# A change to a kernel

A Trainium2 kernel in raw Bass. Each change is traced through the code before it is run; then its result is given, and at the end why.

## The inputs

From the reference program:

~~~python
D_MODEL = 1024
BATCH = 1
SEQ = 256
DEPTH = 2
N_MIXERS = 2
DIFF_HEAD_DIM = 64
DIFF_HEADS = D_MODEL // (2 * DIFF_HEAD_DIM)
MOBA_HEAD_DIM = 64
MOBA_HEADS = D_MODEL // MOBA_HEAD_DIM
MOBA_BLOCK = 256
MOBA_TOPK = 3
Q_BLOCK = 128
MOBA_Q_CHUNK = 16
D_FF = 2816
N_EXPERTS = 8
TOP_K_EXPERTS = 2
D_EXPERT = 3584
NORM_EPS = 1e-6
SUBLN_EPS = 1e-5
N_DIFF_LAYERS = (DEPTH + 1) // 2
N_MOBA_LAYERS = DEPTH // 2
kernel_name = 'hybrid_diffattn_moba_moe_trunk'
_drawn_inputs = setup_inputs
def setup_inputs(seed: int = 0) -> dict:
    key = jax.random.key(seed)
    ks = jax.random.split(key, 18)
    D = D_MODEL
    nrm = jax.random.normal
    return {
        'x': nrm(ks[0], (BATCH, SEQ, D), jnp.float32),
        'norm_mix': 1.0 + 0.02 * nrm(ks[1], (DEPTH, D), jnp.float32),
        'norm_ffn': 1.0 + 0.02 * nrm(ks[2], (DEPTH, D), jnp.float32),
        'diff_w_qkv': nrm(ks[3], (N_DIFF_LAYERS, D, 3 * D), jnp.float32) * D ** -0.5,
        'diff_w_o': nrm(ks[4], (N_DIFF_LAYERS, D, D), jnp.float32) * D ** -0.5,
        'diff_lambda': 0.1 * nrm(ks[5], (N_DIFF_LAYERS, 4, DIFF_HEAD_DIM), jnp.float32),
        'diff_subln': 1.0 + 0.02 * nrm(ks[6], (N_DIFF_LAYERS, 2 * DIFF_HEAD_DIM), jnp.float32),
        'moba_w_qkv': nrm(ks[7], (N_MOBA_LAYERS, D, 3 * D), jnp.float32) * D ** -0.5,
        'moba_w_o': nrm(ks[8], (N_MOBA_LAYERS, D, D), jnp.float32) * D ** -0.5,
        'ffn_w_gate': nrm(ks[9], (N_DIFF_LAYERS, D, D_FF), jnp.float32) * D ** -0.5,
        'ffn_w_up': nrm(ks[10], (N_DIFF_LAYERS, D, D_FF), jnp.float32) * D ** -0.5,
        'ffn_w_down': nrm(ks[11], (N_DIFF_LAYERS, D_FF, D), jnp.float32) * D_FF ** -0.5,
        'moe_router': nrm(ks[12], (N_MOBA_LAYERS, D, N_EXPERTS), jnp.float32) * D ** -0.5,
        'moe_w_gate': nrm(ks[13], (N_MOBA_LAYERS, N_EXPERTS, D, D_EXPERT), jnp.float32) * D ** -0.5,
        'moe_w_up': nrm(ks[14], (N_MOBA_LAYERS, N_EXPERTS, D, D_EXPERT), jnp.float32) * D ** -0.5,
        'moe_w_down': nrm(ks[15], (N_MOBA_LAYERS, N_EXPERTS, D_EXPERT, D), jnp.float32) * D_EXPERT ** -0.5,
        'final_norm': 1.0 + 0.02 * nrm(ks[16], (D,), jnp.float32),
    }
def setup_inputs(seed=0):
    import zlib
    import numpy as np
    out = dict(_drawn_inputs(seed))
    spreads = {}
    factors = {}
    for name, (base, spread) in spreads.items():
        noise = np.random.default_rng([zlib.crc32(name.encode()), seed]).standard_normal(out[name].shape)
        drawn = base * np.exp(spread * noise) if base else spread * noise
        out[name] = __import__('jax').numpy.asarray(drawn.astype(out[name].dtype))
    for name, factor in factors.items():
        out[name] = (out[name] * factor).astype(out[name].dtype)
    return out
~~~

## The kernel

This version passes the check below. Parts that the changes do not touch are left out, as marked.

~~~python
import math
from contextlib import ExitStack
import numpy as np
import concourse.bass as bass
from concourse import mybir
F32 = mybir.dt.float32
F32R = mybir.dt.float32r
I32 = mybir.dt.int32
U32 = mybir.dt.uint32
ALU = mybir.AluOpType
ACT = mybir.ActivationFunctionType
AX = mybir.AxisListType
P = 128
GROUP = 512
RING = 7
# ... lines 16 to 18 left out
GS = 8
SLOT = GS * GROUP
BIG = 1e30
def trunk(nc, x, norm_mix, norm_ffn, diff_w_qkv, diff_w_o, diff_lambda, diff_subln, moba_w_qkv, moba_w_o,
          ffn_w_gate, ffn_w_up, ffn_w_down, moe_router, moe_w_gate, moe_w_up, moe_w_down, final_norm, out):
    _, T, D = x.shape
    TB = T // P
    KD = D // P
    FF = ffn_w_gate.shape[2]
    E, DE = moe_w_gate.shape[1], moe_w_gate.shape[3]
    W = 512
    NF = -(-FF // W)
    NE = DE // W
    FBW = W // P
# ... lines 33 to 45 left out
    QKV = [("qk", 0), ("v", 0), ("qk", 1), ("qk", 2), ("v", 1), ("qk", 3)]
# ... lines 47 to 49 left out
    for layer, (wqkv, wo) in enumerate(((diff_w_qkv, diff_w_o), (moba_w_qkv, moba_w_o))):
        first_slot["qkv", layer] = len(slots)
        for kind, j in QKV:
# ... lines 53 to 56 left out
        if layer == 0:
            first_slot["ffn", 0] = len(slots)
            width = [min(W, FF - c * W) for c in range(NF)]
# ... lines 60 to 69 left out
    NS = len(slots)
    paired = [s for s in range(NS) if len(slots[s][0].shape) == 4]
    full_at = [16 * sum(2 if b in paired else 1 for b in range(s % RING, s + 1, RING)) for s in range(NS)]
    first_group = [sum(g for _, g in slots[:s]) for s in range(NS + 1)]
    NG = first_group[NS]
# ... lines 75 to 93 left out
    item_slots = [("gate", 0, 1, 0), ("up", 0, 1, 0)]
# ... lines 95 to 98 left out
    item_slot = {key: j for j, key in enumerate(item_slots)}
    PAIRED = [(0, 1)] + [(c, 2) for c in range(1, NE, 2)]
    IS = len(item_slots)
    AHEAD_SLOTS = 2
    SHIFT = IS - AHEAD_SLOTS
    assert NE % 2
    IG = GS * IS
    KINDS = "sbsbsbs"
    LAST = len(KINDS)
# ... lines 108 to 126 stand in the diff
    with ExitStack() as ctx:
        def sb(name, shape, dt=F32, stack=ctx):
            return stack.enter_context(nc.sbuf_tensor(name, shape, dt))
        def sem(name):
            return ctx.enter_context(nc.semaphore(name))
        ring, wlo = [], []
        for slot in range(RING):
            raw = ExitStack()
            ring.append(sb(f"ring{slot}", [P, SLOT], F32, raw))
# ... lines 136 to 138 left out
        ahead = [sb("ahead0", [P, SLOT], F32, early)]
# ... lines 140 to 142 left out
        items = ExitStack()
# ... lines 144 to 149 left out
        items = ExitStack()
# ... lines 151 to 156 left out
        ident = sb("ident", [P, P])
        ones = sb("ones", [P, P])
        before = sb("before", [P, P])
# ... lines 160 to 192 left out
        hidT = sb("hidT", [P, FBW, T])
        early = ExitStack()
        ahead.append(sb("ahead1", [P, SLOT], F32, early))
        gain = ahead[1][:, 0:D]
        early.close()
        hhi = sb("hhi", [P, FBW, T], F32R)
        hlo = sb("hlo", [P, FBW, T], F32R)
        ihi = sb("ihi", [P, KD, P], F32R)
        ilo = sb("ilo", [P, KD, P], F32R)
        few_in = resT[:, KD - 2:KD, :].rearrange("p c (k t) -> p (c k) t", t=FEW)
        diagonals = sb("diagonals", [P, 2, 2, TB, P])
        spare = diagonals[:, :, :, :, :].rearrange("p w a b n -> p (w a b n)")
# ... lines 205 to 211 stand in the diff
        rs_of_slot = sb("rs_of_slot", [P, 1])
        ident_r = sb("ident_r", [P, P], F32R)
        rt_parts = sb("rt_parts", [P, KD, 2 * E], F32R)
        top = sb("top", [P, TB, E])
        top_at = sb("top_at", [P, TB, E], U32)
        logitT = sb("logitT", [2 * E, T])
# ... lines 218 to 221 left out
        key = sb("key", [P, E])
# ... lines 223 to 254 left out
        psA = ctx.enter_context(nc.psum_tensor("psA", [P, 2, W], F32))
        psB = ctx.enter_context(nc.psum_tensor("psB", [P, 2, W], F32))
        psY = ctx.enter_context(nc.psum_tensor("psY", [P, 4, W], F32))
# ... lines 258 to 263 left out
        slot_full = [sem(f"slot_full{r}") for r in range(RING)]
        piece_full = [[sem(f"piece_full{a}_{k}") for k in range(FBW - 1)] for a in range(2)]
        ahead_full = [sem(f"ahead_full{a}") for a in range(AHEAD_SLOTS)]
        hi_done = sem("hi_done")
        lo_done = sem("lo_done")
        group_used = sem("group_used")
# ... lines 270 to 322 left out
        logit_mm = sem("logit_mm")
# ... lines 324 to 329 left out
        pick_set = sem("pick_set")
        gather_mm = sem("gather_mm")
        ihi_done = sem("ihi_done")
        ilo_done = sem("ilo_done")
        rs_set = sem("rs_set")
        normed_set = sem("normed_set")
# ... lines 336 to 338 left out
        picks_set = sem("picks_set")
# ... lines 340 to 342 left out
        spread_T_mm = sem("spread_T_mm")
        spread_T_set = sem("spread_T_set")
# ... lines 345 to 351 left out
        m_silu = sem("m_silu")
        m_hid = sem("m_hid")
        m_hidT = sem("m_hidT")
        m_hhi = sem("m_hhi")
# ... lines 356 to 376 left out
        def blocks(t, first, n):
            return t[:, first:first + n, :].rearrange("p k t -> p (k t)")
# ... lines 379 to 390 left out
        def part_of(t, s, g, size=1):
# ... lines 392 to 409 left out
        def out_row(tb):
            return blocks(resT, tb * KD // TB, KD // TB)
        def n_items(eng):
            eng.wait_ge(table_set, 1)
            return eng.value_load(extra[0:1, 0:1], min_val=0, max_val=MAX_ITEMS - E) + E
        def is_ahead(i, j):
            return isinstance(i, int) and i == 0 and RING <= j < RING + AHEAD_SLOTS
        def ring_at(i, j):
# ... lines 418 to 430 stand in the diff
            return not isinstance(i, int) or i >= LAST or i in FEW_AT
        def few_before(i):
            return sum(1 for a in FEW_AT if a < i)
        def split_at(i, m):
            return used_at(i - few_before(i), m)
        def hi_free(i, m):
            if m < HL:
                return used_at(0, GS * (RING + 1)) if i == BIG_AT[0] else used_at(i - 2, IG + m + 2 - HL)
            return used_at(i, m + 2 - HL)
# ... lines 440 to 445 left out
        def y_parts(i):
            if few(i):
                return [blocks(resT, 4, 2)]
            return [out_row(0)[:, half * W:(half + 1) * W] for half in range(2)]
        def scatters(i):
            if not isinstance(i, int) or i >= LAST:
                return {SCATTER_AT[a]: (i - 1, 2 * a, 2 * a + 2) for a in range(2)}
            if not i or i in BIG_AT:
                return {}
            return {SCATTER_AT[a]: (i - 2 + a // 2, a % 2 * 2, a % 2 * 2 + 2) for a in range(4)}
        def scattered(i):
# ... lines 457 to 464 stand in the diff
            return ap.rearrange("q (g p) -> q g p", p=P)
        def rows_of(i):
            return FEW if few(i) else P
        ATTN = [1, 4]
        TURNS = {0: 0, 1: 4, 4: 8}
        GAIN_ROW = (0, 2 * KD, KD, 3 * KD)
        NORM_OF = {0: 0, 2: 1, 3: 2}
# ... lines 472 to 490 left out
        def _(sp):
            for tb in range(TB):
                sp.dma_start(rowbuf[:, tb, :], x[0, tb * P:(tb + 1) * P, :]).then_inc(x_in[tb], 16)
            for s, (src, groups) in enumerate(slots):
                if s == 2:
                    sp.dma_start(lam, diff_lambda[0].partition_broadcast(P)).then_inc(lam_in, 16)
                    sp.dma_start(rt[:, :, :], moe_router[0].rearrange("(k p) e -> p k e", p=P)).then_inc(router_in, 16)
                if s >= RING:
                    sp.wait_ge(group_used, first_group[s - RING + 1])
                dst = ring[s % RING][:, 0:groups * GROUP]
                if s in paired:
                    dst = dst.rearrange("p (k a n) -> p k a n", a=2, n=T)
                    first = 0
                    if s == 0:
                        for j in range(3):
                            ks = slice(2 * j, 2 * j + 2)
                            for a in range(2):
                                sp.dma_start(dst[:, ks, a, :], src[:, ks, a, :]).then_inc(head_in[j], 16)
                        first = 6
                    for a in range(2):
                        sp.dma_start(dst[:, first:, a, :], src[:, first:, a, :]).then_inc(slot_full[s % RING], 16)
                else:
                    dst = dst.rearrange("p (k n) -> p k n", n=src.shape[2])
# ... lines 514 to 557 stand in the diff
                e = sp.value_load(extra[0:1, 1 + i:2 + i], min_val=0, max_val=E - 1)
                item(i, e)
            n = n_items(sp)
            with sp.Fori(LAST, n) as i:
                e = sp.value_load(extra[0:1, bass.ds(i + 1, 1)], min_val=0, max_val=E - 1)
                item(i, e)
            sp.dma_start(gain, final_norm.partition_broadcast(P)).then_inc(gain_in, 16)
            for tb in range(TB):
                sp.wait_ge(out_rows, tb + 1)
                sp.dma_start(out[0, tb * P:(tb + 1) * P, W:D], out_row(tb)[:, W:D]).then_inc(stored, 16)
            sp.wait_ge(stored, 16 * 2 * TB)
        @block.scalar
        def _(act):
            split = [0]
            def split_to(n):
                n = min(-(-n // lo_piece(n)) * lo_piece(n), NG)
                while split[0] < n:
                    m, size = split[0], hi_piece(split[0])
# ... lines 576 to 578 left out
                    elif s == 0 or g == 0:
                        act.wait_ge(slot_full[s % RING], full_at[s])
                    if m >= HL:
                        act.wait_ge(group_used, m + size - HL)
                    nc.scalar.copy(hi_of(m, size), part_of(ring, s, g, size)).then_inc(hi_done, size)
                    split[0] += size
            def squares(b, q):
# ... lines 586 to 591 left out
                part = raw_sq[q if b == 0 else min(q, 1)]
                nc.scalar.activation(part, blocks(resT, 2 * q, 2), ACT.Square, scale=D ** -0.5).then_inc(sq_done, 1)
            def normed_hi(b, q):
# ... lines 595 to 598 left out
                for a in range(2):
                    col = GAIN_ROW[NORM_OF[b]] + 2 * q + a
                    ins = nc.scalar.activation(xhi[:, 2 * q + a, :], raw_block(b, q)[:, a * T:(a + 1) * T], ACT.Copy,
                                               scale=gain_cols[:, col:col + 1])
                ins.then_inc(xhi_done, 1)
            def heads_hi(b, first, last):
                for q in range(first, last):
                    bank = turned(b, q)
                    act.wait_ge(turn_done, TURNS[b] + q + 1)
                    if b == 1:
                        ins = nc.scalar.activation(blocks(xhi, 2 * q, 2), bank, ACT.Copy,
                                                   scale=gain_cols[:, 4 * KD:4 * KD + 1])
# ... lines 611 to 665 left out
            for layer in range(2):
# ... lines 667 to 722 left out
                for c in range(NF):
# ... lines 724 to 727 left out
                    last = down_slot[c - 1] if 0 < c < NF - 1 else up_slot[c]
# ... lines 729 to 741 left out
            nc.scalar.copy(rt_parts[:, :, 0:E], rt[:, :, :]).then_inc(rt_split, 1)
            nc.scalar.copy(ident_r[:, :], ident[:, :])
            nc.scalar.copy(count[:, 0, :], ones[:, :])
            nc.scalar.copy(count[:, 1, :], before[:, :]).then_inc(count_set, 1)
            def item_split(i, first, last):
                for m in range(first, last, 2):
                    j, g = m // GS, m % GS
                    if g == 0:
                        act.wait_ge(slot_full[ring_at(i, j)], slot_landed(i, j))
                    act.wait_ge(group_used, hi_free(i, m))
                    nc.scalar.copy(hi_of(NG + m, 2), item_part(ring, j, g, 2)).then_inc(hi_done, 2)
            def gather_hi(i, q):
                act.wait_ge(gather_mm, 2 * i + (q + 1))
                for a in range(4):
                    k, col = 4 * q + a, GAIN_ROW[3] + 4 * q + a
                    if isinstance(i, int) and i == 0:
                        to, at = few_in[:, k, :], first_bank(q)[:, a * P:a * P + FEW]
                    elif few(i):
                        to, at = few_in[:, k, :], slot_bank(1)[:, a * P + q * FEW:a * P + (q + 1) * FEW]
                    else:
                        to, at = ihi[:, k, :], slot_bank(q)[:, a * P:(a + 1) * P]
                    ins = nc.scalar.activation(to, at, ACT.Copy, scale=gain_cols[:, col:col + 1])
                ins.then_inc(ihi_done, 1)
            def gather_few_rows(i):
                if few(i):
                    act.wait_ge(few_rows_mm, few_at(i))
                    nc.scalar.copy(few_rows_of, slot_bank(0)).then_inc(few_rows_set, 1)
# ... lines 769 to 779 stand in the diff
                n = TB * half + tb
                act.wait_ge(rowT_mm, n + 1)
                if n >= 2:
                    act.wait_ge(sq_done, 4 * 3 + n - 1)
                nc.scalar.activation(raw_sq[n % 2], row_bank(half, tb), ACT.Square, scale=D ** -0.5,
                                     accum_out=ssq[:, half, tb:tb + 1]).then_inc(sq_done, 1)
            split_to(NG)
# ... lines 787 to 795 left out
            act.wait_ge(logit_mm, 1)
            nc.scalar.copy(logitT[:, :], psA[0:2 * E, 0, 0:T]).then_inc(logitT_out, 1)
            act.wait_ge(rowT_mm, TB)
            nc.scalar.copy(rowbuf[:, :, 0:W], psY[:, 0:TB, :]).then_inc(rows_set, 1)
# ... lines 800 to 803 left out
            nc.scalar.copy(pos[:, TB, :], psB[:, 0, 0:E]).then_inc(pos_set, 1)
            act.wait_ge(pick_set, TB)
            nc.scalar.copy(pos[:, 0:TB, :], psA[:, 0, 0:TB * E].rearrange("p (b e) -> p b e", e=E)).then_inc(pos_set, 1)
            for q in range(2):
                gather_hi(0, q)
            def result(i):
                act.wait_ge(group_used, used_at(i, IG))
                if not isinstance(i, int) or i >= 2:
                    act.wait_ge(scatter_mm, scattered(i))
                parts = y_parts(i)
                for half, part in enumerate(parts):
                    nc.scalar.copy(part, psY[:, 0 if few(i) else half, :]).then_inc(y_out, 2 // len(parts))
            def few_rows(i):
# ... lines 817 to 840 stand in the diff
                if not few(i + 1):
                    item_split(i + 1, AHEAD // 2, AHEAD)
            def expert(i):
                done = AHEAD
                for j in range(IS):
                    stop = min(GS * (j + 1) + AHEAD + 2, IG)
# ... lines 847 to 852 left out
                    if j in GATE_END:
                        act.wait_ge(group_used, used_at(i, GS * (j + 1)))
                        c, wide = GATE_END[j]
                        for d in range(c, c + wide):
                            nc.scalar.activation(in_blocks(hid_of(d)), by_block(psA[:, half_of(d), :]), ACT.Silu).then_inc(m_silu, 1)
# ... lines 858 to 868 left out
            for part, (half, tb) in enumerate(PARTS):
                act.wait_ge(scatter_mm, 4 * n + (part - 3))
                nc.scalar.activation((rowbuf[:, 1, :] if tb else squares_of)[:, half * W:(half + 1) * W], sum_bank(half, tb),
                                     ACT.Square, scale=D ** -0.5, accum_out=ssq[:, half, tb:tb + 1]).then_inc(ssq_done, 1)
            for tb in range(TB):
                act.wait_ge(rstd_done, tb + 1)
                act.wait_ge(out_gained, PARTS.index((0, tb)) + 1)
                part = out_row(tb)[:, 0:W]
# ... lines 877 to 1081 left out
        def _(dve):
# ... lines 1083 to 1365 left out
            for tb in range(TB):
                nc.vector.tensor_scalar(pick[:, tb, :].rearrange("p (a n) -> p a n", a=2), repeat(slotno[:, 0:FEW], 1, 2),
                                        psA[:, 0, tb * E:tb * E + 1], f(member[:, tb, 0:1]),
                                        ALU.is_equal, ALU.mult).then_inc(pick_set, 1)
# ... lines 1370 to 1373 left out
            def gather_lo(i, q, bank):
                dve.wait_ge(ihi_done, 2 * i + (q + 1))
                for a in range(4):
                    k, col = 4 * q + a, GAIN_ROW[3] + 4 * q + a
                    nc.vector.scalar_tensor_tensor(
                        out=ilo[:, k, :], in0=bank[:, a * P:(a + 1) * P], scalar=gain_cols[:, col:col + 1],
                        in1=f(ihi[:, k, :]), op0=ALU.mult, op1=ALU.subtract).then_inc(ilo_done, 1)
            def hidden_lo(i, c):
                dve.wait_ge(m_hhi, i * NE + (c + 1))
                nc.vector.tensor_tensor(hlo[:, :, place_of(c)], psB[:, half_of(c), :].rearrange("p (b t) -> p b t", t=P),
                                        f(hhi[:, :, place_of(c)]), ALU.subtract).then_inc(m_hlo, 1)
            def add_rows(i, first, last):
                for part in range(first, last):
                    half, tb = PARTS[part]
                    dve.wait_ge(scatter_mm, 4 * i + (part + 1))
                    r = rowbuf[:, tb, half * W:(half + 1) * W]
                    nc.vector.tensor_tensor(r, slot_bank(half), r, ALU.add).then_inc(add_done, 1)
# ... lines 1391 to 1407 stand in the diff
                    item_halve(i + 1, 0, AHEAD // 2)
                    item_halve(i + 1, AHEAD // 2, AHEAD - 2, 2)
            def expert(i):
                gather_lo(i, 1, slot_bank(1))
                item_halve(i, AHEAD - 2, AHEAD, 2)
                done = AHEAD
                for j in range(IS):
                    stop = min(GS * (j + 1) + AHEAD, IG)
# ... lines 1416 to 1419 left out
                    if j in UP_END:
                        dve.wait_ge(group_used, used_at(i, GS * (j + 1)))
                        c, wide = UP_END[j]
                        for d in range(c, c + wide):
                            dve.wait_ge(m_silu, i * NE + (d + 1))
                            nc.vector.tensor_tensor(in_blocks(hid_of(d)), by_block(psB[:, half_of(d), :]), in_blocks(hid_of(d)),
                                                    ALU.mult).then_inc(m_hid, 1)
# ... lines 1427 to 1435 left out
            for half, tb in PARTS:
                dve.wait_ge(scatter_mm, 4 * n + (PARTS.index((1, tb)) - 3))
                dve.wait_ge(ssq_done, PARTS.index((half, tb)) + 1)
                cs = slice(half * W, (half + 1) * W)
                nc.vector.tensor_tensor(out_row(tb)[:, cs], sum_bank(half, tb), gain[:, cs], ALU.mult).then_inc(out_gained, 1)
            for tb in range(TB):
                dve.wait_ge(rstd_done, tb + 1)
                dve.wait_ge(out_gained, PARTS.index((1, tb)) + 1)
                part = out_row(tb)[:, W:D]
                nc.vector.tensor_scalar(part, part, rstd[:, 1, tb:tb + 1], None, ALU.mult).then_inc(out_rows, 1)
        @block.tensor
        def _(pe):
            mm = nc.tensor.matmul
# ... lines 1449 to 1713 left out
            def gather_rows(i, q):
                if q == 0:
                    pe.wait_ge(normed_set, 1)
                    pe.wait_ge(picks_set, i)
                    if not isinstance(i, int) or i >= 3:
                        pe.wait_ge(add_done, scattered(i - 1))
                if few(i):
                    if q == 0:
                        for tb in range(TB):
                            for half in range(2):
                                ins = mm(slot_bank(0)[half * FEW:(half + 1) * FEW, :], pick[:, tb, 0:FEW],
                                         normed[:, tb, half * W:(half + 1) * W], start=tb == 0, stop=tb == TB - 1)
                        ins.then_inc(few_rows_mm, 1)
                    else:
                        pe.wait_ge(few_rows_set, few_at(i))
                        for a in range(4):
                            ins = nc.tensor.transpose(slot_bank(1)[:, a * P:(a + 1) * P], few_rows_of[:, a * P:(a + 1) * P],
                                                      ident[:, :])
                        ins.then_inc(gather_mm, 2)
                else:
                    for tb in range(TB):
                        for k in range(4 * q, 4 * q + 4):
                            ins = mm(slot_bank(q)[:, (k % 4) * P:(k % 4 + 1) * P], normed[:, tb, k * P:(k + 1) * P], pick[:, tb, :],
                                     start=tb == 0 and k % 4 == 0, stop=tb == TB - 1, skip_group_check=True)
                    ins.then_inc(gather_mm, 1)
            def spread_T():
                pe.wait_ge(diagonals_set, 1)
                for what in range(2):
                    for a in range(2):
                        for tb in range(TB):
                            at = (a * TB + tb) * P
                            ins = mm(psY[:, 2 + what, at:at + P], ones[:, :], diagonals[:, what, a, tb, :], start=True, stop=True)
                ins.then_inc(spread_T_mm, 1)
            def scatter(i, first, last):
# ... lines 1748 to 1751 left out
                for half, tb in PARTS[first:last]:
                    cs = slice(tb * P, (tb + 1) * P)
                    if few(i):
                        rows = slice(half * FEW, (half + 1) * FEW)
                        s_, y = spread[rows, cs], y_parts(i)[0][rows, :]
                    else:
                        s_, y = spread[:, cs], y_parts(i)[half]
                    mm(slot_bank(half), s_, y, start=True, stop=True).then_inc(scatter_mm, 1)
            def hidden_turn(i, c):
                pe.wait_ge(m_hid, i * NE + (c + 1))
# ... lines 1762 to 1817 stand in the diff
                    pe.wait_ge(m_silu, i * NE + c)
                if kind == "up" and c and part == 0:
                    pe.wait_ge(m_hlo, hlo_at(i, c - 1))
                if kind == "down" and c == 0:
                    pe.wait_ge(y_out, 2 * i)
                if kind == "down":
                    pe.wait_ge(m_hlo, hlo_at(i, c))
                for g in range(GS):
                    m = GS * j + g
# ... lines 1827 to 1836 left out
                    else:
# ... lines 1838 to 1840 left out
                        ps = (psA if kind == "gate" else psB)[:, half, :]
                        ins = three(ps, ihi[:, k, :], ilo[:, k, :], wh, wl, k == 0, k == KD - 1)
                    if g % 2:
                        ins.then_inc(group_used, 2)
# ... lines 1845 to 1850 left out
            for tb in range(TB):
                ins = mm(psB[:, 1, 0:1], pick[:, tb, :], rstd[:, 0, tb:tb + 1], start=tb == 0, stop=tb == TB - 1)
            ins.then_inc(norm_mm, 1)
            def expert(i):
                for j in range(IS):
                    item_slot_products(i, j)
                    for c in TURN_AFTER.get(j, []):
                        hidden_turn(i, c)
            def start_sum(i, half, tb):
# ... lines 1860 to 1885 stand in the diff
                else:
                    expert(i)
            n = n_items(pe)
            with pe.Fori(LAST, n) as i:
                few_rows(i)
            pe.wait_ge(spread_set, n)
            pe.wait_ge(y_out, 2 * n)
            for half, tb in PARTS:
                rows = slice(half * FEW, (half + 1) * FEW)
                mm(sum_bank(half, tb), spread[rows, tb * P:(tb + 1) * P], y_parts(n - 1)[0][rows, :], start=False, stop=True,
                   skip_group_check=True).then_inc(scatter_mm, 1)
_INS = ["x", "norm_mix", "norm_ffn", "diff_w_qkv", "diff_w_o", "diff_lambda", "diff_subln", "moba_w_qkv", "moba_w_o",
        "ffn_w_gate", "ffn_w_up", "ffn_w_down", "moe_router", "moe_w_gate", "moe_w_up", "moe_w_down", "final_norm"]
def kernel(**inputs):
# ... lines 1900 to 1903 left out
    for name in _INS:
        a = np.ascontiguousarray(inputs[name])
        arrays[f"in_{name}"] = a
        args.append(nc.dram_tensor(f"in_{name}", a.shape, mybir.dt.from_np(a.dtype), kind="ExternalInput").ap())
    args.append(nc.dram_tensor("out", inputs["x"].shape, F32, kind="ExternalOutput").ap())
    trunk(nc, *args)
    return run_bass_kernel_spmd(nc, [arrays], core_ids=[0]).results[0]["out"]
~~~

## The check

Each version is built for the chip and then run in the instruction-level simulator with its race detector on. The run must end, and the outputs must be finite and agree with the reference within bounds. A version can fail by a data race, a semaphore race, a deadlock, NaN or inf, wrong values, a read of memory that it has not written, or a refusal by the build. The simulator fills memory that was never written with NaN and refuses most reads of bytes that still belong to an earlier tile.

## Change 1, to the kernel above

~~~diff
--- before.py
+++ after.py
@@ -108,19 +108,67 @@
     FEW = P // 2
     BIG_AT = [i for i in range(LAST) if KINDS[i] == "b"]
     FEW_AT = [i for i in range(E) if i not in BIG_AT]
-    FEW_HALF = W // 2
+    UNITS_OF = [(0, 3), (3, 4)]
+    few_slots = []
+    for u, (c, n) in enumerate(UNITS_OF):
+        few_slots += [(kind, u, part) for kind in ("gate", "up") for part in range(n)]
+    for u, (c, n) in enumerate(UNITS_OF):
+        few_slots += [("down", u, part) for part in range(n)]
+    few_slot = {key: j for j, key in enumerate(few_slots)}
+    FEW_END = [[few_slot[kind, u, n - 1] + 1 for u, (c, n) in enumerate(UNITS_OF)] for kind in ("gate", "up")]
+    FEW_TURN = {few_slot["gate", 1, 0]: 0, few_slot["down", 0, 0]: 1}
+    assert len(few_slots) == IS and sum(n for c, n in UNITS_OF) == NE
     MAX_ITEMS = E + 5
-    END_GATHER = [item_slot["gate", 5, 2, 0], item_slot["down", 3, 1, 0]]
-    SUM_AT = {item_slot["gate", 5, 2, 1]: (1, 0), item_slot["up", 5, 2, 0]: (0, 1), item_slot["up", 5, 2, 1]: (1, 1),
-              item_slot["down", 4, 1, 0]: (0, 0)}
+    END_GATHER = [few_slot["down", 0, 1], few_slot["down", 0, 2]]
+    SUM_AT = {few_slot["up", 1, 1]: (1, 0), few_slot["up", 1, 2]: (0, 0), few_slot["up", 1, 3]: (0, 1),
+              few_slot["down", 1, 0]: (1, 1)}
     BIG_GATHER = [GS * (IS - 2), GS * (IS - 1) + 2]
-    FEW_GATHER = [GS * (IS - 3), GS * (IS - 2)]
     GATE_END = {item_slot["gate", c, wide, wide - 1]: (c, wide) for c, wide in PAIRED}
     UP_END = {item_slot["up", c, wide, wide - 1]: (c, wide) for c, wide in PAIRED}
     TURN_AFTER = {item_slot["gate", 1, 2, 0]: [0], item_slot["down", 0, 1, 0]: [1, 2]}
     TURN_AFTER.update({item_slot["down", c - 2, 1, 0]: [c] for c in range(3, NE)})
-    SPREAD_AT = item_slot["gate", 5, 2, 0]
-    SCATTER_AT = [item_slot[kind, c, 2, 0] for c in (3, 5) for kind in ("gate", "up")]
+    SPREAD_AT = few_slot["up", 1, 3]
+    SCATTER_AT = [few_slot[at] for at in (("gate", 1, 0), ("gate", 1, 2), ("up", 1, 2), ("up", 1, 3))]
+    def row_parts(u, part):
+        n, at, parts = UNITS_OF[u][1], 0, []
+        while at < GS:
+            k, q = divmod(GS * part + at, n)
+            size = min(n - q, GS - at)
+            parts.append((k, q, size, at))
+            at += size
+        return parts
+    def row_runs(u, part):
+        n, runs = UNITS_OF[u][1], []
+        for k, q, size, at in row_parts(u, part):
+            if size == n and runs and runs[-1][3] == n:
+                runs[-1][1] += 1
+            else:
+                runs.append([k, 1, q, size, at])
+        return runs
+    def column_parts(u, part):
+        n, parts = UNITS_OF[u][1], []
+        width = n * W // 2
+        for k, q, size, at in row_parts(u, part):
+            edges = {q * W, (q + size) * W} | {x for half in range(2) for b in range(2)
+                                               for x in [half * width + b * W] if q * W < x < (q + size) * W}
+            edges = sorted(edges)
+            here = []
+            for a, b in zip(edges, edges[1:]):
+                half, col = divmod(a, width)
+                here.append((k, col // W, half, col % W, b - a, at * W + a - q * W))
+            parts += sorted(here)
+        return parts
+    def down_rows(u, part):
+        n = UNITS_OF[u][1]
+        return [divmod(FBW * part + a, 2 * n) for a in range(FBW)]
+    def down_runs(u, part):
+        runs = []
+        for a, (half, g) in enumerate(down_rows(u, part)):
+            if runs and runs[-1][0] == half:
+                runs[-1][2] += 1
+            else:
+                runs.append([half, g, 1, a])
+        return runs
     assert LAST == E - 1 and FEW_AT[0] == 0 and len(FEW_AT) == 5
     assert IS % RING == 0 and IG % HL == 0 and all(g == GS for _, g in slots[-RING:])
     assert NG % 4 == 0 and all(g % 4 == 0 for _, g in slots)
@@ -205,7 +253,8 @@
         few_rows_of = spare[:, 0:W]
         spread = spare[:, W:W + T]
         squares_of = sb("squares_of", [P, D])
-        few_hid = squares_of[:, :].rearrange("p (c k t) -> p c k t", k=FBW, t=P)
+        few_hid = [squares_of[:, 0:6 * P].rearrange("p (k t) -> p k t", t=P),
+                   hidT[:, :, :].rearrange("p b (a t) -> p (b a) t", t=P)]
         pick = sb("pick", [P, TB, P])
         pickT = sb("pickT", [P, T], F32R)
         sum_parts = sb("sum_parts", [2 * E, E])
@@ -418,13 +467,23 @@
             if not isinstance(i, int) or i:
                 return (NS + SHIFT + j) % RING
             return (NS + (j if j < RING else j - AHEAD_SLOTS)) % RING
+        def transfers(i, j):
+            if not few(i):
+                return 1
+            kind, u, part = few_slots[j]
+            if kind == "down":
+                return 1 if not isinstance(i, int) and j >= IS - 2 else len(down_runs(u, part))
+            return len(row_runs(u, part))
         def slot_landed(i, j):
             r = ring_at(i, j)
             last = max(s for s in range(NS) if s % RING == r)
-            if isinstance(i, int) and i == 0:
-                return full_at[last] + 16 * ((j if j < RING else j - AHEAD_SLOTS) // RING + 1)
-            in_first = sum(1 for n in range(SHIFT) if (NS + n) % RING == r)
-            return (i - 1) * (16 * IS // RING) + full_at[last] + 16 * (in_first + j // RING + 1)
+            static = i if isinstance(i, int) else LAST
+            n = sum(transfers(a, b) for a in range(static) for b in range(IS) if ring_at(a, b) == r and not is_ahead(a, b))
+            n += sum(transfers(i, b) for b in range(j + 1) if ring_at(i, b) == r and not is_ahead(i, b))
+            if isinstance(i, int):
+                return full_at[last] + 16 * n
+            each = sum(transfers(i, b) for b in range(IS) if ring_at(i, b) == r)
+            return (i - (LAST - 1)) * (16 * each) + (full_at[last] + 16 * (n - each))
         def used_at(i, m):
             return i * IG + (NG + m)
         def few(i):
@@ -457,8 +516,12 @@
             return 4 * (i - 1 if isinstance(i, int) and i in BIG_AT else i)
         def sum_bank(half, tb):
             return psY[:, 1 + half, :] if tb else psA[:, half, :]
-        def few_act(n):
-            return blocks(hidT, n % 2 * 2, 2)[:, 0:PAIRED[n][1] * FEW_HALF]
+        def few_wide(u):
+            return UNITS_OF[u][1] * W // 2
+        def few_cols(ps, u):
+            return ps[:, :, :].rearrange("p b n -> p (b n)")[:, 0:few_wide(u)]
+        def few_act(u):
+            return hidT[:, :, :].rearrange("p b n -> p (b n)")[:, 0:few_wide(u)]
         def by_block(ap):
             return ap.rearrange("q (p g) -> q g p", p=P)
         def in_blocks(ap):
@@ -514,44 +577,59 @@
                     sp.dma_start(dst, src).then_inc(slot_full[s % RING], 16)
             used_past = sp.alloc_register("used_past")
             sp.reg_mov(used_past, NG + GS * (1 - RING))
-            def load(i, j, dst, src):
-                if is_ahead(i, j):
-                    sp.dma_start(dst, src).then_inc(ahead_full[j - RING], 16)
-                    return
-                sp.wait_ge(group_used, used_past)
-                sp.dma_start(dst, src).then_inc(slot_full[ring_at(i, j)], 16)
-                sp.reg_add(used_past, used_past, GS)
-            def load_pieces(i, j, dst, src):
-                sp.wait_ge(group_used, used_past)
-                for k in range(FBW):
-                    landed = piece_full[j - IS + 2][k] if k < FBW - 1 else slot_full[ring_at(i, j)]
-                    sp.dma_start(dst[:, k * D:(k + 1) * D], src[:, k * D:(k + 1) * D]).then_inc(landed, 16)
-                sp.reg_add(used_past, used_past, GS)
-            def item(i, e):
+            def big_item(i, e):
                 for j, (kind, c, wide, part) in enumerate(item_slots):
-                    first = isinstance(i, int) and i == 0
-                    if first and j == RING:
-                        sp.wait_ge(group_used, NG)
-                    if first and j == RING + 1:
-                        sp.wait_ge(logit_mm, 1)
-                    if first and j == 2 * RING + AHEAD_SLOTS:
-                        sp.reg_add(used_past, used_past, GS * AHEAD_SLOTS)
                     if kind == "down":
-                        src = moe_w_down[0][e, c * W:(c + 1) * W, :]
-                        if few(i) and c == 0:
-                            src = src.rearrange("(h p g) n -> p h (g n)", p=P, g=2)
-                        else:
-                            src = src.rearrange("(p g) n -> p (g n)", p=P)
+                        src = moe_w_down[0][e, c * W:(c + 1) * W, :].rearrange("(p g) n -> p (g n)", p=P)
                     else:
                         w, rows = moe_w_gate if kind == "gate" else moe_w_up, D // wide
                         src = w[0][e, part * rows:(part + 1) * rows, c * W:(c + wide) * W].rearrange("(k p) n -> p k n", p=P)
-                    dst = (ahead[j - RING] if is_ahead(i, j) else ring[ring_at(i, j)])[:, :]
+                    dst = ring[ring_at(i, j)][:, :]
                     if len(src.shape) == 3:
                         dst = dst.rearrange("p (k n) -> p k n", n=src.shape[2])
-                    if j >= IS - 2 and not isinstance(i, int):
-                        load_pieces(i, j, dst, src)
+                    sp.wait_ge(group_used, used_past)
+                    sp.dma_start(dst, src).then_inc(slot_full[ring_at(i, j)], 16)
+                    sp.reg_add(used_past, used_past, GS)
+            def few_columns(e, kind, u, part, dst, landed):
+                c, n = UNITS_OF[u]
+                w = moe_w_gate if kind == "gate" else moe_w_up
+                src = w[0][e, :, c * W:(c + n) * W].rearrange("(k p) n -> p k n", p=P)
+                for k, rows, q, size, at in row_runs(u, part):
+                    to = dst[:, at * W:(at + rows * size) * W].rearrange("p (k n) -> p k n", k=rows)
+                    sp.dma_start(to, src[:, k:k + rows, q * W:(q + size) * W]).then_inc(landed, 16)
+            def few_down(e, u, part, half):
+                c, n = UNITS_OF[u]
+                first = c * W + half * few_wide(u)
+                return moe_w_down[0][e, first:first + few_wide(u), :].rearrange("(p g) n -> p (g n)", p=P)
+            def few_item(i, e):
+                for j, (kind, u, part) in enumerate(few_slots):
+                    if isinstance(i, int) and i == 0 and j == RING:
+                        sp.wait_ge(group_used, NG)
+                    if isinstance(i, int) and i == 0 and j == RING + 1:
+                        sp.wait_ge(logit_mm, 1)
+                    if isinstance(i, int) and i == 0 and j == 2 * RING + AHEAD_SLOTS:
+                        sp.reg_add(used_past, used_past, GS * AHEAD_SLOTS)
+                    if is_ahead(i, j):
+                        few_columns(e, kind, u, part, ahead[j - RING], ahead_full[j - RING])
+                        continue
+                    dst, landed = ring[ring_at(i, j)], slot_full[ring_at(i, j)]
+                    sp.wait_ge(group_used, used_past)
+                    if kind != "down":
+                        few_columns(e, kind, u, part, dst, landed)
+                    elif not isinstance(i, int) and j >= IS - 2:
+                        for a, (half, g) in enumerate(down_rows(u, part)):
+                            sp.dma_start(dst[:, a * D:(a + 1) * D], few_down(e, u, part, half)[:, g * D:(g + 1) * D]).then_inc(
+                                piece_full[j - IS + 2][a] if a < FBW - 1 else landed, 16)
                     else:
-                        load(i, j, dst, src)
+                        for half, g, rows, a in down_runs(u, part):
+                            sp.dma_start(dst[:, a * D:(a + rows) * D],
+                                         few_down(e, u, part, half)[:, g * D:(g + rows) * D]).then_inc(landed, 16)
+                    sp.reg_add(used_past, used_past, GS)
+            def item(i, e):
+                if few(i):
+                    few_item(i, e)
+                else:
+                    big_item(i, e)
             item(0, 0)
             sp.wait_ge(table_set, 1)
             for i in range(1, LAST):
@@ -769,11 +847,10 @@
             def hidden_hi(i, c):
                 act.wait_ge(m_hidT, i * NE + (c + 1))
                 nc.scalar.copy(hhi[:, :, place_of(c)], psB[:, half_of(c), :].rearrange("p (b t) -> p b t", t=P)).then_inc(m_hhi, 1)
-            def few_hidden(i, n):
-                c, wide = PAIRED[n]
-                act.wait_ge(m_hidT, i * NE + (c + wide))
-                nc.scalar.copy(few_hid[:, n % 2, 0:2 * wide, :],
-                               psB[:, 1, 0:wide * FEW_HALF].rearrange("p (b t) -> p b t", t=P)).then_inc(m_hhi, wide)
+            def few_hidden(i, u):
+                c, n = UNITS_OF[u]
+                act.wait_ge(m_hidT, i * NE + (c + n))
+                nc.scalar.copy(few_hid[u], few_cols(psB, u).rearrange("p (b t) -> p b t", t=P)).then_inc(m_hhi, n)
             def raw_hi(first, n):
                 nc.scalar.copy(T_part(0, first, n), blocks(resT, first, n)).then_inc(thi_done, n)
             def row_square(half, tb):
@@ -817,24 +894,18 @@
                 first = isinstance(i, int) and i == 0
                 if first:
                     act.wait_ge(rs_set, 1)
-                for n, (c, wide) in enumerate(PAIRED):
-                    if first and n == 3:
+                for u, (c, n) in enumerate(UNITS_OF):
+                    act.wait_ge(group_used, used_at(i, GS * FEW_END[0][u]))
+                    nc.scalar.activation(in_blocks(few_act(u)), by_block(few_cols(psA, u)), ACT.Silu,
+                                         scale=rs_of_slot[:, 0:1] if first else 1.0).then_inc(m_silu, n)
+                    if first and u:
                         act.wait_ge(spread_T_mm, 1)
                         nc.scalar.copy(row_and_weight[:, :, :, :].rearrange("p w a t -> p (w a t)"),
                                        psY[:, 2:4, :].rearrange("p b n -> p (b n)")).then_inc(spread_T_set, 1)
-                    act.wait_ge(group_used, used_at(i, GS * (item_slot["gate", c, wide, wide - 1] + 1)))
-                    nc.scalar.activation(in_blocks(few_act(n)), by_block(psA[:, 0, 0:wide * FEW_HALF]), ACT.Silu,
-                                         scale=rs_of_slot[:, 0:1] if first else 1.0).then_inc(m_silu, wide)
-                    if not isinstance(i, int) and n == 3:
-                        for q in range(2):
-                            gather_hi(i + 1, q)
-                    few_hidden(i, n)
-                    if not isinstance(i, int) and n == 2:
-                        gather_few_rows(i + 1)
-                if isinstance(i, int):
-                    gather_few_rows(i + 1)
-                    for q in range(2):
-                        gather_hi(i + 1, q)
+                    few_hidden(i, u)
+                gather_few_rows(i + 1)
+                for q in range(2):
+                    gather_hi(i + 1, q)
                 if not few(i + 1):
                     item_split(i + 1, 0, AHEAD // 2)
                 result(i)
@@ -1391,17 +1462,17 @@
             dve.wait_ge(norm_mm, 4)
             nc.vector.tensor_copy(rs_of_slot[:, :], psB[:, 1, 0:1]).then_inc(rs_set, 1)
             def few_rows(i):
-                for n, (c, wide) in enumerate(PAIRED):
-                    dve.wait_ge(m_silu, i * NE + (c + wide))
-                    dve.wait_ge(group_used, used_at(i, GS * (item_slot["up", c, wide, wide - 1] + 1)))
-                    up_, act_ = by_block(psB[:, 0, 0:wide * FEW_HALF]), in_blocks(few_act(n))
+                for u, (c, n) in enumerate(UNITS_OF):
+                    dve.wait_ge(m_silu, i * NE + (c + n))
+                    dve.wait_ge(group_used, used_at(i, GS * FEW_END[1][u]))
+                    up_, act_ = by_block(few_cols(psB, u)), in_blocks(few_act(u))
                     if isinstance(i, int) and i == 0:
                         nc.vector.scalar_tensor_tensor(out=act_, in0=up_, scalar=rs_of_slot[:, 0:1], in1=act_,
-                                                       op0=ALU.mult, op1=ALU.mult).then_inc(m_hid, wide)
+                                                       op0=ALU.mult, op1=ALU.mult).then_inc(m_hid, n)
                         continue
-                    nc.vector.tensor_tensor(act_, up_, act_, ALU.mult).then_inc(m_hid, wide)
-                    for at, what in scatters(i).items():
-                        if n in (1, 2) and (at < SPREAD_AT) == (n == 1):
+                    nc.vector.tensor_tensor(act_, up_, act_, ALU.mult).then_inc(m_hid, n)
+                    if u == 0:
+                        for what in scatters(i).values():
                             add_rows(*what)
                 if not few(i + 1):
                     gather_lo(i + 1, 0, slot_bank(0))
@@ -1762,56 +1833,54 @@
                 for fb in range(FBW):
                     ins = nc.tensor.transpose(psB[:, half_of(c), fb * P:(fb + 1) * P], hid_of(c)[:, fb * P:(fb + 1) * P], ident[:, :])
                 ins.then_inc(m_hidT, 1)
-            def few_turn(i, n):
-                c, wide = PAIRED[n]
-                pe.wait_ge(m_hid, i * NE + (c + wide))
-                for fb in range(2 * wide):
-                    ins = nc.tensor.transpose(psB[:, 1, fb * P:(fb + 1) * P], few_act(n)[:, fb * P:(fb + 1) * P], ident[:, :])
-                ins.then_inc(m_hidT, wide)
+            def few_turn(i, u):
+                c, n = UNITS_OF[u]
+                pe.wait_ge(m_hid, i * NE + (c + n))
+                for fb in range(2 * n):
+                    ins = nc.tensor.transpose(few_cols(psB, u)[:, fb * P:(fb + 1) * P], few_act(u)[:, fb * P:(fb + 1) * P],
+                                              ident[:, :])
+                ins.then_inc(m_hidT, n)
+            def few_columns(i, kind, u, part, raw):
+                for n, (k, bank, half, to, size, at) in enumerate(column_parts(u, part)):
+                    if kind == "gate" and u == 0 and (part == 0 and n == 0 or k == KD // 2 and bank == half == 0 and not to):
+                        pe.wait_ge(ihi_done, 2 * i + k // (KD // 2) + 1)
+                    ins = mm((psA if kind == "gate" else psB)[half * FEW:(half + 1) * FEW, bank, to:to + size], few_in[:, k, :],
+                             raw[:, at:at + size], start=k == 0, stop=k == KD - 1, skip_group_check=True)
+                ins.then_inc(group_used, GS)
+            def few_down(i, j, u, part, raw):
+                for a, (left, g) in enumerate(down_rows(u, part)):
+                    if not isinstance(i, int) and j >= IS - 2:
+                        if a < FBW - 1:
+                            pe.wait_ge(piece_full[j - IS + 2][a], 16 * (i - (LAST - 1)))
+                        else:
+                            pe.wait_ge(slot_full[ring_at(i, j)], slot_landed(i, j))
+                    for half in range(2):
+                        ins = mm(psY[half * FEW:(half + 1) * FEW, 0, :], few_hid[u][:, g, left * FEW:(left + 1) * FEW],
+                                 raw[:, a * D + half * W:a * D + (half + 1) * W], start=u == part == a == 0,
+                                 stop=j == IS - 1 and a == FBW - 1)
+                ins.then_inc(group_used, GS)
             def few_products(i, j):
-                kind, c, wide, part = item_slots[j]
-                raw = ahead[j - RING] if is_ahead(i, j) else ring[ring_at(i, j)]
-                if kind == "gate" and c and part == 0:
+                kind, u, part = few_slots[j]
+                c, n = UNITS_OF[u]
+                raw = (ahead[j - RING] if is_ahead(i, j) else ring[ring_at(i, j)])[:, :]
+                if kind == "gate" and u and part == 0:
                     pe.wait_ge(m_silu, i * NE + c)
-                if kind == "down" and c == 0 and (not isinstance(i, int) or i):
+                if kind == "up" and u and part == 0:
+                    pe.wait_ge(m_hhi, i * NE + c)
+                if kind == "up" and u == part == 0 and isinstance(i, int) and i == 0:
+                    pe.wait_ge(rs_set, 1)
+                if kind == "down" and u == part == 0 and (not isinstance(i, int) or i):
                     pe.wait_ge(y_out, 2 * i)
                 if kind == "down":
-                    pe.wait_ge(m_hhi, i * NE + (c + 1))
-                pieces = j >= IS - 2 and not isinstance(i, int)
+                    pe.wait_ge(m_hhi, i * NE + (c + n))
                 if is_ahead(i, j):
-                    pe.wait_ge(ahead_full[j - RING], 16)
-                elif not pieces:
+                    pe.wait_ge(ahead_full[j - RING], 16 * len(row_runs(u, part)))
+                elif isinstance(i, int) or j < IS - 2:
                     pe.wait_ge(slot_full[ring_at(i, j)], slot_landed(i, j))
-                for g in range(GS):
-                    m = GS * j + g
-                    if pieces and g % 2 == 0:
-                        if g // 2 < FBW - 1:
-                            pe.wait_ge(piece_full[j - IS + 2][g // 2], 16 * (i - (LAST - 1)))
-                        else:
-                            pe.wait_ge(slot_full[ring_at(i, j)], slot_landed(i, j))
-                    if isinstance(i, int) and m in FEW_GATHER:
-                        gather_rows(i + 1, FEW_GATHER.index(m))
-                    if j == 0 and g % 4 == 0:
-                        pe.wait_ge(ihi_done, 2 * i + g // 4 + 1)
-                    at = raw[:, g * GROUP:(g + 1) * GROUP]
-                    if kind == "down":
-                        k, half = g // 2, g % 2
-                        if c == 0:
-                            x = few_hid[:, 0, k % 2, k // 2 * FEW:(k // 2 + 1) * FEW]
-                        else:
-                            x = few_hid[:, (c + 1) // 2 % 2, k, (c + 1) % 2 * FEW:((c + 1) % 2 + 1) * FEW]
-                        ins = mm(psY[half * FEW:(half + 1) * FEW, 0, :], x, at, start=c == 0 and k == 0,
-                                 stop=c == NE - 1 and k == FBW - 1)
-                    elif wide == 1:
-                        ps = psA if kind == "gate" else psB
-                        for half in range(2):
-                            ins = mm(ps[half * FEW:(half + 1) * FEW, 0, 0:FEW_HALF], few_in[:, g, :],
-                                     at[:, half * FEW_HALF:(half + 1) * FEW_HALF], start=g == 0, stop=g == KD - 1)
-                    else:
-                        ps, k, half = psA if kind == "gate" else psB, part * KD // 2 + g // 2, g % 2
-                        ins = mm(ps[half * FEW:(half + 1) * FEW, 0, :], few_in[:, k, :], at, start=k == 0, stop=k == KD - 1)
-                    if g % 2:
-                        ins.then_inc(group_used, 2)
+                if kind == "down":
+                    few_down(i, j, u, part, raw)
+                else:
+                    few_columns(i, kind, u, part, raw)
             def item_slot_products(i, j):
                 kind, c, wide, part = item_slots[j]
                 if kind == "gate" and c and part == 0:
@@ -1860,26 +1929,25 @@
                 pe.wait_ge(add_done, 4 * i)
                 if half and tb:
                     pe.wait_ge(few_rows_set, few_at(i + 1))
-                elif not half and not tb:
-                    pe.wait_ge(m_hid, i * NE + NE)
+                elif not tb:
+                    pe.wait_ge(m_silu, i * NE + NE)
                 mm(sum_bank(half, tb), ident[:, :], rowbuf[:, tb, half * W:(half + 1) * W], start=True, stop=False,
                    skip_group_check=True)
             def few_rows(i):
-                turns = {item_slot["gate", 1, 2, 0]: 0}
-                for n in range(1, len(PAIRED)):
-                    turns[item_slot["down", max(PAIRED[n][0] - 2, 0), 1, 0]] = n
                 for j in range(IS):
                     if j in scatters(i):
                         scatter(*scatters(i)[j])
                     if isinstance(i, int) and i == 0 and j == SPREAD_AT:
                         spread_T()
-                    if not isinstance(i, int) and j in END_GATHER:
+                    if j in END_GATHER:
+                        if isinstance(i, int) and i == 0:
+                            pe.wait_ge(spread_T_set, 1)
                         gather_rows(i + 1, END_GATHER.index(j))
                     if not isinstance(i, int) and j in SUM_AT:
                         start_sum(i, *SUM_AT[j])
                     few_products(i, j)
-                    if j in turns:
-                        few_turn(i, turns[j])
+                    if j in FEW_TURN:
+                        few_turn(i, FEW_TURN[j])
             for i in range(LAST):
                 if few(i):
                     few_rows(i)
~~~

### Trace

1. Hunks in order.
- Tables: units (0,3) and (3,4) replace PAIRED for few items. New slot order, FEW_END, FEW_TURN, END_GATHER, SUM_AT, SPREAD_AT, SCATTER_AT and layout helpers.
- `few_hid`: 768 columns of `squares_of` for unit 0, all of `hidT` for unit 1.
- `transfers`, `slot_landed`: several DMAs may raise one `slot_full`.
- `few_cols`, `few_act`: two-bank views of psA/psB, and `hidT`.
- SP: `big_item` and `few_item` with row runs and down runs.
- ACT: `few_hidden`, `few_rows` by unit. DVE: `few_rows` by unit.
- PE: turns, column and down products, `group_used` raised by GS. `start_sum` waits, gathers moved, `spread_T_set` wait added.

2. Slot numbers. DE=3584 gives NE=7, IS=21, IG=168, SHIFT=19. Few slots: gate0 0-2, up0 3-5, gate1 6-9, up1 10-13, down0 14-16, down1 17-20. FEW_END is [[3,10],[6,14]], turns come after slots 6 and 14, END_GATHER is [15,16], scatters are at 6, 8, 12, 13, and sums at 11, 12, 13, 17. The assertion of 21 slots and 7 columns holds.

3. Does the packing cover each weight once? Unit 0, part 0: rows k=0,1 whole, two thirds of k=2. Part 1: the last third of k=2, k=3,4, one third of k=5. Part 2: the rest of k=5, k=6,7. Each totals 8 groups. Runs number 2, 3, 2, and `to` is cut with the same `at` and size. Unit 1 has two whole rows per part, one run. Down0 has runs 1, 2, 1; down1 has one each. The last row read is 1536+1024+1024=3584, in bounds.

4. Are the PSUM pieces legal? Unit 0 cuts at 512, 768, 1280. Part 0 of k=2 covers 0-1024: half 0 bank 0, half 0 bank 1 (256 columns), half 1 bank 0 columns 0-255. Part 1 starts at 1024: half 1 bank 0 columns 256-511, then bank 1. No piece crosses a bank. `start=k == 0` falls in part 0, where row 0 is whole: one starting matmul per bank and half. The Trainium skill's PSUM page has a starting matmul clear a bank over the quadrants written; the halves are different quadrant pairs, so no group loses its bits.

5. Does the hidden order agree with the down rows? `by_block` puts hidden p*6+g at block g, lane p. The transpose makes p the partition, with half on the columns. `few_down` on SP reads row first+p*6+g, and PE uses `few_hid[u][:, g, left*FEW:...]` with the same (left, g) from `down_rows`. Unit 1 is the same with 8 blocks. The start fires once per half at `u == part == a == 0`, the stop at slot 20. Values agree.

6. Does `slot_landed` count what SP raises? For integer i it sums transfers of earlier items plus b≤j of item i, skipping ahead slots. For the loop at i=LAST=7 the terms give `full_at + 16*n`, and each later trip adds 16*each. In the loop, slots 19 and 20 raise `slot_full` once, on piece 3, and `transfers` returns 1 there. Pieces 0-2 are awaited at 16*(i-6). Static item 6 uses whole runs and `down_runs`. With several DMAs in flight on one semaphore, a partial count would be unsafe by the skill's DMA page; here the wait is for the total, and the next user of the slot is issued only after `group_used`.

7. Ring reuse. `used_past` starts at NG-48. Item 0 slots 7 and 8 go to `ahead` and `continue`. At j=9 it is NG+8, which is slot 0 consumed. At j=16 it is NG+64+16=NG+80, which is slot 9 consumed. The ahead parts are gate1 parts 1 and 2, one run, awaited at 16.

8. `few_hid[1]` overlays `few_act`: is a value overwritten early? Unit 0 activation lies in `hidT`. PE turns it after slot 6, ACT's `few_hidden(0)` waits `m_hidT`, then silu(1) rewrites `hidT`. Unit 1 is transposed to psB, and only then does ACT copy back into `hidT`. The next item's silu waits for later `group_used`, behind this item's down1 matmuls, which complete in order on PE. Closed. `few_hid[0]` in `squares_of` is rewritten for the next item only after that item's turn.

9. psA and psB between engines. gate1 waits `m_silu` i*7+3 before reusing psA. few_turn(0) waits `m_hid` i*7+3, so DVE has left psB. up1 waits `m_hhi` i*7+3, so ACT has left it. few_turn(1) waits `m_hid` i*7+7. down1 waits `m_hhi` i*7+7, before the next up0. Sums (1,0) at 11 and (0,0) at 12 both wait `m_silu` i*7+7; without the widened `elif not tb` bank 1 would collide with silu(1). Closed.

10. Does the new psA bank 1 or psB bank 1 meet an older reader at item 0? psB bank 1 holds the norm result read into `rs_of_slot`; the added `pe.wait_ge(rs_set, 1)` before up0 closes it. The pos copies stand before `gather_hi(0, q)` on ACT, and gate0 waits `ihi_done`. psA bank 1 would be exposed if `first_bank(1)` lay there, since gate0's first wait is only `ihi_done` 1 and row 4's is 2. The definition of `first_bank` is left out, so this stays open and no fault is shown.

11. Row halves of `few_in`: unit 0 waits 2i+1 at its first piece, and 2i+2 at the first piece of k=4, which `sorted(here)` makes bank 0, half 0, column 0. Later pieces follow on PE. `few_in` is rewritten for item i+1 only after `gather_mm` from slot 16, past the last read at slot 13.

12. Can the engines wait in a circle? At i=2 PE scatters at 6, 8, 12, 13 and DVE does all eight adds in unit 0 before its unit 1 product. DVE has already raised `m_hid` by 3, so the turn at 6 passes; ACT's copy lets slot 10 go; no PE wait before slot 13 needs DVE's unit 1. Only the turn after slot 14 does, after the last scatter. At i=0 ACT waits `spread_T_mm` after silu(1); PE issues it at 13, and the gather at 15 waits `spread_T_set`, raised before `few_hidden(1)`. No circle. The GpSimd lines are left out, but scatter still precedes gather in both old and new order.

13. Loop gathers and sums. gather(i+1,0) at 15, q=1 at 16 behind `few_rows_set`, sum (1,1) at 17 behind the same. If psY bank 2 serves as slot bank 0, its reader is finished. The adds for trip i total 4*i, reached after the scatter at 8, as `start_sum` requires.

14. Legality. The DVE product has one PSUM input. ACT reads span two banks, which the skill's advanced page permits on TRN2. No added SBUF tensor; `few_hid` reuses existing bytes.

15. Weighing. Layout, transfer counts and waits agree where printed. The riskiest new access is the use of both psA/psB banks: closed in steady state by `m_silu` and `m_hhi`, and at item 0 by `rs_set`, except for the unseen `first_bank`. The other risk, `hidT` as both activation and transposed hidden, is closed by `act.wait_ge(m_hidT, i * NE + (c + n))`. The forecast is a pass.

Verdict before the run: it passes the check (chance of passing: 75 in 100).

### Result

The version passed the check. It also gave the right result on a Trainium2 chip.

## Why change 1 passed

A near version failed with a data race:

~~~text
PsumBankConflict: PSUM bank conflict (core 0): PE WRITE(psY) and the earlier Activation READ(psY) both use PSUM bank 6, partitions 0-31, and nothing orders them: the earlier instruction is Activation instruction #365 and engine PE is only synchronized with Activation instructions through #364.
Prior Instruction I-2045 : ACT TensorCopy wait:S[spread_T_mm]>=1 out=[dt.float32@row_and_weight_set:[[1024, 128], [1, 1024]]] in=[dt.float32@psY_set+1024:[[2048, 128], [1, 1024]]]  update:S[spread_T_set]++1
[cut]
~~~

From that version to this one:

~~~diff
--- before.py
+++ after.py
@@ -1941,4 +1941,6 @@
                         spread_T()
                     if j in END_GATHER:
+                        if isinstance(i, int) and i == 0:
+                            pe.wait_ge(spread_T_set, 1)
                         gather_rows(i + 1, END_GATHER.index(j))
                     if not isinstance(i, int) and j in SUM_AT:
~~~

The easiest place to break was item 0's end. `spread_T()` runs at slot 13 and fills `psY[:, 2 + what, ...]`. ACT copies `psY[:, 2:4, :]` out, now after the unit 1 Silu. PE reaches `gather_rows(1, 0)` at slot 15, writing `slot_bank(0)`. `slot_bank`'s definition is left out. The message puts PE's psY write in bank 6, which is psY index 2 if psA, psB and psY take the eight banks in order, and so one of the copy's two banks.

Without the added lines, PE's last link to ACT is the turn after slot 14: `m_hid` 7 needs `m_silu` 7, likely instruction #364. The copy, #365, comes later in ACT's queue, and `m_hhi` 7 is awaited only at slot 17. So nothing orders copy and gather, which is what the message says. `pe.wait_ge(spread_T_set, 1)` orders them, since the copy itself raises that semaphore.

In the kernel before the change the copy stood before the fourth Silu, so the last turn's `m_hid` wait likely covered it; the slot order there is partly left out.

The rule, from the Trainium skill's PSUM page and the message, is that two engines on one bank and quadrant must be ordered. The near version on a chip: not run.

The trace in hindsight. The forecast was right. Step 12 came nearest: it quotes "the gather at 15 waits `spread_T_set`", but uses it only to rule out a circle, never as the guard of a psY bank that ACT is still reading. Step 15 therefore ranks psA/psB as riskiest and passes over the place that broke in the near version.



Step 10 rested on the unseen `first_bank`, and step 13 on a guess ("If psY bank 2 serves as slot bank 0"). The passing run finds no conflict at item 0, which settles step 10's doubt for the checker; the chip run shows only a right result. The message's bank 6 supports step 13's guess. Step 12 also left GpSimd's lines unread; the run ended, so no circle arose in it.

To carry over. When a PSUM read by one engine is moved behind the instruction whose semaphore another engine follows, check whether that engine's next write to the bank still waits on the read itself or on a later compute instruction or drain in the reader's queue.
